# A change to a kernel

A Trainium2 kernel in Tile for eight cores. Each change is traced through the code before it is run; then its result is given, and at the end why.

## The inputs

From the reference program:

~~~python
D_MODEL = 1024
BATCH = 1
SEQ = 1024
DEPTH = 1
CHUNK = 64
D_MIX = D_MODEL
D_HGRN = D_MIX // 2
D_CONV = D_MIX - D_HGRN
HGRN_HEAD_DIM = 128
HGRN_HEADS = D_HGRN // HGRN_HEAD_DIM
CONV_WIDTH = 3
CONV_GROUPS = 8
EPS = 1e-6
IN_COLS = 4 * D_HGRN + 4 * D_CONV
kernel_name = "hgrn2_shortconv_parallel_hybrid"
_drawn_inputs = setup_float32
def setup_float32(seed: int = 0) -> dict:
    key = jax.random.key(0)
    ks = jax.random.split(key, 9)
    f32 = jnp.float32
    x = jax.random.normal(ks[0], (BATCH, SEQ, D_MODEL), f32)
    norm_gain = 1.0 + 0.02 * jax.random.normal(ks[1], (DEPTH, D_MODEL), f32)
    w_in = jax.random.normal(ks[2], (DEPTH, D_MODEL, IN_COLS), f32) * D_MODEL ** -0.5
    lb_logits = 1.0 + 0.1 * jax.random.normal(ks[3], (DEPTH + 1, D_HGRN), f32)
    conv_w = jax.random.normal(ks[4], (DEPTH, CONV_WIDTH, D_CONV), f32) * CONV_WIDTH ** -0.5
    hgrn_norm_gain = 1.0 + 0.02 * jax.random.normal(ks[5], (DEPTH, D_HGRN), f32)
    conv_norm_gain = 1.0 + 0.02 * jax.random.normal(ks[6], (DEPTH, D_CONV), f32)
    w_out = jax.random.normal(ks[7], (DEPTH, D_MIX, D_MODEL), f32) * D_MIX ** -0.5
    final_norm_gain = 1.0 + 0.02 * jax.random.normal(ks[8], (D_MODEL,), f32)
    return {"x": x, "norm_gain": norm_gain, "w_in": w_in, "lb_logits": lb_logits,
            "conv_w": conv_w, "hgrn_norm_gain": hgrn_norm_gain,
            "conv_norm_gain": conv_norm_gain, "w_out": w_out,
            "final_norm_gain": final_norm_gain}
def setup_float32(seed=0):
    import zlib
    import numpy as np
    out = dict(_drawn_inputs(seed))
    spreads = {}
    factors = {}
    for name, (base, spread) in spreads.items():
        noise = np.random.default_rng([zlib.crc32(name.encode()), seed]).standard_normal(out[name].shape)
        drawn = base * np.exp(spread * noise) if base else spread * noise
        out[name] = __import__('jax').numpy.asarray(drawn.astype(out[name].dtype))
    for name, factor in factors.items():
        out[name] = (out[name] * factor).astype(out[name].dtype)
    return out
def setup_inputs():
    return {k: jnp.asarray(v).astype(jnp.bfloat16) for k, v in setup_float32(0).items()}
~~~

## The kernel

This version passes the check below.

~~~python
import ml_dtypes
import numpy as np
import concourse.bass as bass
import concourse.tile as tile
from concourse import mybir
from concourse.kernels.custom_comms.operand import DstId, remote_transfer
from concourse.libnrt import (
    TRN2_NUM_CORES_PER_NODE,
    PhysicalAddress,
    get_dma_mask_from_physical,
    logical_to_physical_core_id,
)
NODE = TRN2_NUM_CORES_PER_NODE
FP = mybir.dt.float32
BF = mybir.dt.bfloat16
ACT = mybir.ActivationFunctionType
ALU = mybir.AluOpType
P = 128
T = 512
EPS = 1e-6
def input_shard_spec():
    heads = ("core_b", "hbm")
    return {
        "x": (None, "core_a", None),
        "lb_logits": (None, heads),
        "conv_w": (None, None, heads),
        "hgrn_norm_gain": (None, heads),
        "conv_norm_gain": (None, heads),
    }
def _peer(node, lg, rank):
    src = logical_to_physical_core_id(lg, node, trn_type="TRN2")
    dst = logical_to_physical_core_id(lg - lg % 8 + rank, node, trn_type="TRN2")
    pa = PhysicalAddress.from_phys(dst)
    return DstId(rid=pa.rid, pnc=pa.pnc), get_dma_mask_from_physical(src, dst)
def _pick(mask, taken, n):
    free = [e for e in range(16) if (mask & ~taken) >> e & 1][:n]
    assert len(free) == n
    return sum(1 << e for e in free)
def kernel(tc: tile.TileContext, ins: dict, outs: list) -> None:
    nc = tc.nc
    x = ins["x"][0]
    w_in = ins["w_in"][0]
    w_out = ins["w_out"][0]
    out = outs[0][0]
    eye = np.eye(P, dtype=np.float32)
    s = np.arange(P)
    tri = (s[:, None] % 64 <= s[None, :64]).astype(np.float32)
    blk = (s[:, None] // 64 == s[None, :] // 64).astype(np.float32) / 64.0
    ctab = nc.inline_tensor(np.concatenate([eye, tri, blk], axis=1).astype(ml_dtypes.bfloat16), name="ctab")
    with (
        tc.sbuf_pool(name="sb", bufs=1) as sb,
        tc.psum_pool(name="ps", bufs=8) as ps,
    ):
        def bank(shape, dt=FP, name="bank"):
            return ps.tile(shape, dt, name=name, tag="bank")
        E = mybir.EngineType
        ms = tc.manual_schedule(engines={E.Activation, E.PE, E.DVE, E.Pool})
        ms.__enter__()
        nc.scalar.preload_act_table_set("silu_and_others")
        xt = []
        h_t = nc.tensor.partition_id() % 4
        for m in range(4):
            xm = sb.tile([P, 1024], BF, name=f"x{m}")
            nc.sync.dma_start(out=xm[:], in_=x[m * P : (m + 1) * P, :])
            xt.append(xm)
        rows = sb.tile([16, P], BF, name="rows")
        cst = sb.tile([P, 320], BF, name="cst")
        warm = sb.tile([P, T], BF, name="warm")
        nc.vector.memset(rows[:], 0.0)
        nc.vector.memset(warm[:], 0.0)
        nc.scalar.dma_start(out=cst[:], in_=ctab[:, :])
        nc.scalar.dma_start(out=rows[0:8, :], in_=ins["norm_gain"][0].rearrange("(r c) -> r c", c=P))
        nc.scalar.dma_start(out=rows[10:12, :], in_=ins["lb_logits"][:, :])
        nc.gpsimd.dma_start(out=rows[8:9, :], in_=ins["hgrn_norm_gain"][:, :])
        nc.gpsimd.dma_start(out=rows[9:10, :], in_=ins["conv_norm_gain"][:, :])
        nc.gpsimd.dma_start(out=rows[12:15, :], in_=ins["conv_w"][0])
        ident = cst[:, 0:128]
        tri2 = cst[:, 128:192]
        blkones = cst[:, 192:320]
        pid = nc.sync.partition_id()
        h_s = pid % 4
        col = dict(q=0, f=1, i=2, za=3, u=4, b=5, c=6, zb=7)
        order = ["f", "i", "q", "u", "c", "b", "za", "zb"]
        w_v = w_in.rearrange("(k p) c -> p k c", p=P)
        W = {}
        for g in order:
            wg = sb.tile([P, 8, P], BF, name=f"w_{g}")
            nc.sync.dma_start(out=wg[:], in_=w_v[:, :, bass.ds(h_s * P + col[g] * 512, P)])
            W[g] = wg
        wo = sb.tile([P, 8, 1024], BF, name="wo")
        def load_wo(ab):
            for sl in range(4):
                row = ((h_g + sl) % 4) * P + ab * 512
                nc.gpsimd.dma_start(out=wo[:, 4 * ab + sl, :], in_=w_out[bass.ds(row, P), :])
        xr = sb.tile([P, 1024], BF, name="xr")
        nc.sync.dma_start(out=xr[:], in_=x[bass.ds(h_s * P, P), :])
        fg = sb.tile([P, 1024], BF, name="fg")
        nc.sync.dma_start(out=fg[:], in_=ins["final_norm_gain"][None, :].to_broadcast([P, 1024]))
        hh = sb.tile([P, 8, 2], BF, name="hh")
        s_in = sb.tile([P, P], BF, name="s_in")
        mix_in = [sb.tile([P, 3, P], BF, name=f"mix_in{i}") for i in range(2)]
        rb = sb.tile([P, 8, 1024], BF, name="rb")
        coll = tc.collective(
            replica_groups=[list(range(8))],
            shared_outs=[hh[:], s_in[:], mix_in[0][:], mix_in[1][:], rb[:]],
            sems=12,
        )
        cc = coll.__enter__()
        sem_x, sem_s = cc.sems[:2]
        sem_m = cc.sems[2:4]
        sem_o = [None] + list(cc.sems[4:11])
        sem_h = cc.sems[11]
        def arms():
            for arm in tc.SwitchCoreId([mybir.EngineType.Pool], n=4 * NODE):
                yield arm.node_id_4 & 1, arm.logical, arm.logical % 8
        zero = sb.tile([P, P], BF, name="zero")
        nc.gpsimd.memset(zero[:], 0.0)
        ones = sb.tile([P, P], BF, name="ones")
        nc.vector.memset(ones[:], 1.0 / P)
        unit = sb.tile([P, P], BF, name="unit")
        nc.vector.memset(unit[:], 1.0)
        nhalf = sb.tile([P, 1], FP, name="nhalf")
        nc.gpsimd.memset(nhalf[:], -0.5)
        epst = sb.tile([P, 1], FP, name="epst")
        nc.vector.memset(epst[:], EPS)
        reset = sb.tile([P, 2, P], BF, name="reset")
        nc.vector.memset(reset[:], 1.0)
        nc.vector.memset(reset[:, :, 0:1], 0.0)
        sc = sb.tile([P, 4, P], BF, name="sc")
        nc.vector.memset(sc[:], 0.0)
        par = sb.tile([P, 16], FP, name="par")
        lbd = sb.tile([P, 4], FP, name="lbd")
        nfb = sb.tile([P, 1], FP, name="nfb")
        gain_a, gain_b = par[:, 8:9], par[:, 9:10]
        fa, fb = lbd[:, 2:3], lbd[:, 3:4]
        cw = par[:, 12:15]
        hT = sb.tile([P, 8, T], BF, name="hT")
        ss = sb.tile([P, 8], FP, name="ss")
        rs = sb.tile([P, 4], FP, name="rs")
        diag = [sb.tile([P, P], BF, name=f"diag{m}") for m in range(4)]
        junk = [sb.tile([P, 1024], BF, name=f"junk{m}") for m in range(4)]
        hx = sb.tile([P, 8, 2], BF, name="hx")
        wb = bank([P, T])
        def spin(n):
            for _ in range(n):
                nc.tensor.matmul(wb[:], warm[:, 0:P], warm[:], start=True, stop=True)
        spin(3)
        CUT = 640
        def stat_act(m):
            nc.scalar.activation(junk[m][:, 0:CUT], xt[m][:, 0:CUT], ACT.Square, scale=1.0 / 32, accum_out=ss[:, m : m + 1])
        def stat_dve(m):
            nc.vector.scalar_tensor_tensor(
                junk[m][:, CUT:], xt[m][:, CUT:], 1.0 / 1024, xt[m][:, CUT:], ALU.mult, ALU.mult, accum_out=ss[:, m + 4 : m + 5])
        def stat_end(m):
            c = ss[:, m : m + 1]
            nc.vector.tensor_scalar(c, c, ss[:, m + 4 : m + 5], EPS, ALU.add, ALU.add)
            nc.gpsimd.tensor_tensor(rs[:, m : m + 1], c, nhalf[:], ALU.pow)
        def mkdiag(m):
            nc.vector.tensor_scalar(diag[m][:], ident, rs[:, m : m + 1], None, ALU.mult)
        pp = bank([P, 16], BF)
        def trans(tp, m):
            for k in range(8):
                nc.tensor.matmul(
                    tp[k // 2][:, k % 2, (m % 2) * P : (m % 2 + 1) * P], xt[m][:, k * P : (k + 1) * P], ident, start=True, stop=True)
        def evac_dve(pair, tp, j):
            sl = slice(pair * 256, (pair + 1) * 256)
            nc.vector.tensor_tensor(
                hT[:, 2 * j : 2 * j + 2, sl], tp[j][:], par[:, 2 * j : 2 * j + 2].unsqueeze(2).to_broadcast([P, 2, 256]), ALU.mult)
        def evac_act(pair, tp, j):
            sl = slice(pair * 256, (pair + 1) * 256)
            for i in range(2):
                k = 2 * j + i
                nc.scalar.activation(hT[:, k, sl], tp[j][:, i, :], ACT.Copy, scale=par[:, k : k + 1])
        th = sb.tile([P, T], FP, name="th")
        lf = sb.tile([P, T], FP, name="lf")
        kk = sb.tile([P, T], FP, name="kk")
        b = sb.tile([P, 4, P], FP, name="b")
        be = sb.tile([P, 4, P], FP, name="be")
        enb = sb.tile([P, T], FP, name="enb")
        eb = sb.tile([P, 4, P], FP, name="eb")
        kinv = sb.tile([P, T], BF, name="kinv")
        flat = lambda ap: ap.rearrange("p a c -> p (a c)")
        rsb = sb.tile([P, T], BF, name="rsb")
        tp0 = [bank([P, 2, 256]) for _ in range(4)]
        tp1 = [bank([P, 2, 256]) for _ in range(4)]
        for m in range(2):
            stat_act(m)
            stat_dve(m)
            stat_end(m)
            trans(tp0, m)
        nc.tensor.transpose(pp[:], rows[:], cst[0:16, 0:16])
        stat_act(2)
        stat_dve(2)
        nc.vector.tensor_copy(par[:], pp[:])
        evac_dve(0, tp0, 0)
        evac_act(0, tp0, 2)
        stat_end(2)
        mkdiag(0)
        evac_dve(0, tp0, 1)
        evac_act(0, tp0, 3)
        nc.vector.tensor_sub(lbd[:, 0:1], par[:, 10:11], par[:, 11:12])
        nc.scalar.activation(lbd[:, 1:2], lbd[:, 0:1], ACT.Tanh, scale=0.5)
        trans(tp1, 2)
        trans(tp1, 3)
        stat_dve(3)
        stat_act(3)
        mkdiag(1)
        stat_end(3)
        h_g = nc.gpsimd.partition_id() % 4
        load_wo(0)
        evac_dve(1, tp1, 0)
        evac_act(1, tp1, 2)
        evac_dve(1, tp1, 1)
        evac_act(1, tp1, 3)
        mkdiag(2)
        mkdiag(3)
        nc.vector.tensor_scalar(lbd[:, 2:3], lbd[:, 1:2], 0.25, 0.75, ALU.mult, ALU.add)
        nc.vector.tensor_scalar(lbd[:, 3:4], lbd[:, 1:2], -0.25, 0.25, ALU.mult, ALU.add)
        nc.vector.tensor_scalar(nfb[:], fb, -1.0, None, ALU.mult)
        rs_ps = [bank([P, 256]) for _ in range(2)]
        f_ps = [bank([P, 256]) for _ in range(2)]
        korder = [0, 1, 4, 5, 2, 3, 6, 7]
        def proj_f(hf):
            for k in korder:
                nc.tensor.matmul(f_ps[hf][:], W["f"][:, k, :], hT[:, k, hf * 256 : (hf + 1) * 256], start=(k == 0), stop=(k == 7))
        def rs_rows(hf):
            for m in (2 * hf, 2 * hf + 1):
                nc.tensor.matmul(rs_ps[hf][:, (m % 2) * P : (m % 2 + 1) * P], unit[:], diag[m][:], start=True, stop=True)
        def tanh_f(hf):
            sl = slice(hf * 256, (hf + 1) * 256)
            nc.vector.tensor_tensor(th[:, sl], f_ps[hf][:], rsb[:, sl], ALU.mult)
            nc.scalar.activation(th[:, sl], th[:, sl], ACT.Tanh, scale=0.5)
        def save_rs(hf):
            nc.scalar.copy(rsb[:, hf * 256 : (hf + 1) * 256], rs_ps[hf][:])
        v_ps = bank([P, 4, P])
        def proj_v(ms_):
            for m in ms_:
                for k in range(8):
                    nc.tensor.matmul(v_ps[:, m, :], hT[:, k, m * P : (m + 1) * P], W["i"][:, k, :], start=(k == 0), stop=(k == 7))
        proj_f(0)
        rs_rows(0)
        save_rs(0)
        for k in korder:
            nc.tensor.matmul(f_ps[1][:], W["f"][:, k, :], hT[:, k, 256:], start=(k == 0), stop=(k == 7))
            if k == 3:
                rs_rows(1)
        save_rs(1)
        tanh_f(0)
        proj_v(range(4))
        tanh_f(1)
        nc.vector.tensor_tensor(hx[:], hT[:, :, 510:512], rsb[:, 510:512].unsqueeze(1).to_broadcast([P, 8, 2]), ALU.mult)
        for node, lg, r in arms():
            dst, mask = _peer(node, lg, r ^ 4)
            cc.remote_dma_fused([remote_transfer(
                dst_ids=[dst], dma_engine_mask=_pick(mask, 0, 4), remote_sem=sem_x.sem,
                src=flat(hx[:]) if r < 4 else zero[:, 0:16], dst=flat(hh[:]))])
        hn = sb.tile([P, 8, T], BF, name="hn")
        for k in range(4):
            nc.gpsimd.tensor_tensor(hn[:, k, :], hT[:, k, :], rsb[:], ALU.mult)
        cc.wait_inc(sem_x, 4, acquire=[hh[:]])
        def proj_k(acc, g, ks, rhs):
            for k in ks:
                nc.tensor.matmul(acc, W[g][:, k, :], rhs(k), start=(k == 0), stop=(k == 7))
        def raw(k):
            return hT[:, k, :]
        def full(k):
            return hn[:, k, :]
        nc.scalar.preload_act_table_set("natural_log_exp_and_others")
        halves = [(slice(h * 256, (h + 1) * 256), slice(2 * h, 2 * h + 2)) for h in range(2)]
        for sl, s2 in halves:
            nc.scalar.activation(lf[:, sl], th[:, sl], ACT.Ln, bias=fa, scale=fb)
            nc.vector.tensor_scalar(kk[:, sl], th[:, sl], nfb[:], fb, ALU.mult, ALU.add)
        for k in range(4, 8):
            nc.vector.tensor_tensor(hn[:, k, :], hT[:, k, :], rsb[:], ALU.mult)
        v = sb.tile([P, 4, P], BF, name="v")
        for m in range(4):
            nc.scalar.activation(v[:, m, :], v_ps[:, m, :], ACT.Copy, scale=rs[:, m : m + 1])
        q_ps = bank([P, T])
        proj_k(q_ps[:], "q", range(8), raw)
        for sl, s2 in halves:
            nc.vector.tensor_tensor_scan(flat(b[:, s2, :]), flat(reset[:]), lf[:, sl], 0.0, ALU.mult, ALU.add)
            nc.vector.tensor_tensor(be[:, s2, :], b[:, s2, :], b[:, s2, 63:64].to_broadcast([P, 2, P]), ALU.subtract)
        for sl, s2 in halves:
            nc.scalar.activation(enb[:, sl], flat(be[:, s2, :]), ACT.Exp, scale=-1.0)
            nc.vector.tensor_mul(kinv[:, sl], kk[:, sl], enb[:, sl])
        nc.scalar.activation(flat(eb[:]), flat(be[:]), ACT.Exp)
        e63 = sb.tile([P, 4], FP, name="e63")
        nc.scalar.activation(e63[:], b[:, :, 63], ACT.Exp)
        u_p = bank([P, T])
        proj_k(u_p[:], "u", range(8), raw)
        c_p = bank([P, T])
        def proj_c(ks):
            for k in ks:
                nc.tensor.matmul(c_p[:], W["c"][:, k, :], hn[:, k, :], start=(k == 4), stop=(k == 3))
        proj_c([4])
        kT_ps = bank([P, 4, P], BF)
        for m in range(4):
            nc.tensor.transpose(kT_ps[:, m, :], kinv[:, m * P : (m + 1) * P], ident)
        proj_c([5, 6, 7, 0])
        kT = sb.tile([P, 4, P], BF, name="kT")
        nc.scalar.copy(kT[:], kT_ps[:])
        us = sb.tile([P, T + 2], BF, name="us")
        ur = sb.tile([P, T], FP, name="ur")
        nc.scalar.copy(ur[:], u_p[:])
        nc.gpsimd.tensor_tensor(us[:, 2:], ur[:], rsb[:], ALU.mult)
        ebr = sb.tile([P, T], FP, name="ebr")
        nc.vector.tensor_mul(ebr[:], flat(eb[:]), rsb[:])
        qd = sb.tile([P, 4, P], BF, name="qd")
        nc.vector.tensor_mul(flat(qd[:]), q_ps[:], ebr[:])
        G = sb.tile([P, 4], FP, name="G")
        nc.vector.tensor_mul(G[:, 0:3], eb[:, 0:3, 127], e63[:, 1:4])
        up = bank([P, 4, P])
        for m in range(4):
            nc.tensor.matmul(up[:, m, :], kT[:, m, :], v[:, m, :], start=True, stop=True)
        proj_c([1, 2, 3])
        X = [None]
        t0 = sb.tile([P, P], FP, name="t0")
        nc.vector.tensor_copy(t0[:], up[:, 0, :])
        tcur = t0[:]
        pf = sb.tile([P, 4], FP, name="pf")
        nc.gpsimd.tensor_copy(pf[:, 0:1], e63[:, 0:1])
        for m in range(3):
            xm = sb.tile([P, P], BF, name=f"X{m + 1}")
            tn = sb.tile([P, P], FP, name=f"t{m + 1}")
            nc.vector.scalar_tensor_tensor(tn[:], tcur, G[:, m : m + 1], up[:, m + 1, :], ALU.mult, ALU.add)
            nc.scalar.activation(xm[:], tcur, ACT.Copy, scale=G[:, m : m + 1])
            X.append(xm)
            tcur = tn[:]
            nc.gpsimd.tensor_tensor(pf[:, m + 1 : m + 2], pf[:, m : m + 1], G[:, m : m + 1], ALU.mult)
        s_end = sb.tile([P, P], BF, name="s_end")
        nc.vector.tensor_scalar(s_end[:], tcur, eb[:, 3, 127:128], None, ALU.mult)
        for node, lg, r in arms():
            dst, mask = _peer(node, lg, r ^ 4)
            cc.remote_dma_fused([remote_transfer(
                dst_ids=[dst], dma_engine_mask=_pick(mask, 0, 8), remote_sem=sem_s.sem,
                src=s_end[:] if r < 4 else zero[:], dst=s_in[:])])
        cc.wait_inc(sem_s, 8, acquire=[s_in[:]])
        sd_ps = bank([P, 4, 64])
        sf_ps = bank([64, 4, 64])
        for m in range(4):
            lo, hi = kinv[:, m * P : m * P + 64], kinv[:, m * P + 64 : (m + 1) * P]
            nc.tensor.matmul(sd_ps[0:64, m, :], lo, qd[:, m, 0:64], start=True, stop=True)
            nc.tensor.matmul(sd_ps[64:128, m, :], hi, qd[:, m, 64:], start=True, stop=True)
            nc.tensor.matmul(sf_ps[:, m, :], lo, qd[:, m, 64:], start=True, stop=True)
        nc.scalar.copy(sc[0:64, :, 64:], sf_ps[:])
        qf = sb.tile([P, 4, P], BF, name="qf")
        nc.gpsimd.tensor_tensor(qf[:], qd[:], pf[:].unsqueeze(2).to_broadcast([P, 4, P]), ALU.mult)
        load_wo(1)
        hal = bank([P, 2, 2])
        for gi, g in enumerate(("u", "c")):
            for k in range(8):
                nc.tensor.matmul(hal[:, gi, :], W[g][:, k, :], hh[:, k, :], start=(k == 0), stop=(k == 7))
        cu = sb.tile([P, T + 2], BF, name="cu")
        nc.vector.tensor_mul(cu[:, 2:], c_p[:], us[:, 2:])
        nc.vector.tensor_copy(us[:, 0:2], hal[:, 0, :])
        nc.vector.tensor_mul(cu[:, 0:2], hal[:, 1, :], us[:, 0:2])
        y1 = sb.tile([P, T], FP, name="y1")
        nc.scalar.activation(y1[:], cu[:, 0:T], ACT.Copy, scale=cw[:, 0:1])
        for lo in (0, 64):
            part = slice(lo, lo + 64)
            nc.vector.tensor_tensor(
                sc[part, :, part], sd_ps[part], tri2[part].unsqueeze(1).to_broadcast([64, 4, 64]), ALU.mult)
        y2 = sb.tile([P, T], FP, name="y2")
        nc.vector.scalar_tensor_tensor(y2[:], cu[:, 1 : T + 1], cw[:, 1:2], y1[:], ALU.mult, ALU.add)
        y3 = sb.tile([P, T], FP, name="y3")
        nc.vector.scalar_tensor_tensor(y3[:], cu[:, 2 : T + 2], cw[:, 2:3], y2[:], ALU.mult, ALU.add)
        b_p = bank([P, T])
        proj_k(b_p[:], "b", range(5), full)
        o_ps = bank([P, T])
        for m in range(4):
            nc.tensor.matmul(o_ps[:, m * P : (m + 1) * P], v[:, m, :], sc[:, m, :], start=(m == 0), stop=False, skip_group_check=True)
        for m in range(1, 4):
            nc.tensor.matmul(o_ps[:, m * P : (m + 1) * P], X[m][:], qd[:, m, :], start=False, stop=False, skip_group_check=True)
        proj_k(b_p[:], "b", range(5, 8), full)
        nc.tensor.matmul(o_ps[:], s_in[:], flat(qf[:]), start=False, stop=True, skip_group_check=True)
        sq_a = sb.tile([P, T], BF, name="sq_a")
        nc.scalar.activation(sq_a[:], o_ps[:], ACT.Square)
        yb = sb.tile([P, T], BF, name="yb")
        nc.vector.tensor_mul(yb[:], b_p[:], y3[:])
        sq_b = sb.tile([P, T], BF, name="sq_b")
        nc.vector.tensor_mul(sq_b[:], yb[:], yb[:])
        ms_p = [bank([P, T]) for _ in range(2)]
        zb_p = [bank([P, 256]) for _ in range(2)]
        def proj_zb(hf, ks):
            for k in ks:
                nc.tensor.matmul(
                    zb_p[hf][:], W["zb"][:, k, :], hn[:, k, hf * 256 : (hf + 1) * 256], start=(k == 0), stop=(k == 7))
        za_p = bank([P, T])
        proj_k(za_p[:], "za", range(1), full)
        nc.tensor.matmul(ms_p[0][:], ones[:], sq_a[:], start=True, stop=True)
        proj_k(za_p[:], "za", range(1, 4), full)
        nc.tensor.matmul(ms_p[1][:], blkones, sq_b[:], start=True, stop=True)
        proj_k(za_p[:], "za", range(4, 8), full)
        proj_zb(0, range(8))
        proj_zb(1, range(8))
        rn = [sb.tile([P, T], FP, name=f"rn{ab}") for ab in range(2)]
        on = [sb.tile([P, T], BF, name=f"on{ab}") for ab in range(2)]
        sz_b = sb.tile([P, T], BF, name="sz_b")
        mix = [sb.tile([P, T], BF, name=f"mix{h}") for h in range(2)]
        def send_mix(ab):
            for node, lg, r in arms():
                tr, taken = [], 0
                for slot in range(3):
                    j = (r - slot - 1) % 4
                    dst, mask = _peer(node, lg, (r & 4) + j)
                    m = _pick(mask, taken, 4)
                    taken |= m
                    tr.append(remote_transfer(
                        dst_ids=[dst], dma_engine_mask=m, remote_sem=sem_m[ab].sem,
                        src=mix[ab][:, j * P : (j + 1) * P], dst=mix_in[ab][:, slot, :]))
                cc.remote_dma_fused(tr)
        for ab in range(2):
            nc.scalar.activation(rn[ab][:], ms_p[ab][:], ACT.Ln, bias=epst[:])
            nc.scalar.activation(rn[ab][:], rn[ab][:], ACT.Exp, scale=-0.5)
        nc.vector.scalar_tensor_tensor(on[0][:], o_ps[:], gain_a, rn[0][:], ALU.mult, ALU.mult)
        nc.vector.scalar_tensor_tensor(on[1][:], yb[:], gain_b, rn[1][:], ALU.mult, ALU.mult)
        nc.scalar.preload_act_table_set("silu_and_others")
        sz_a = sb.tile([P, T], BF, name="sz_a")
        for hf in range(2):
            sl = slice(hf * 256, (hf + 1) * 256)
            nc.scalar.activation(sz_a[:, sl], za_p[:, sl], ACT.Silu)
            nc.vector.tensor_mul(mix[0][:, sl], on[0][:, sl], sz_a[:, sl])
        send_mix(0)
        for hf in range(2):
            sl = slice(hf * 256, (hf + 1) * 256)
            nc.scalar.activation(sz_b[:, sl], zb_p[hf][:], ACT.Silu)
            nc.vector.tensor_mul(mix[1][:, sl], on[1][:, sl], sz_b[:, sl])
        send_mix(1)
        nc.scalar.preload_act_table_set("natural_log_exp_and_others")
        pid_a = nc.scalar.partition_id()
        for ab in range(2):
            cc.wait_inc(sem_m[ab], 12, acquire=[mix_in[ab][:]])
        y = sb.tile([P, 1024], BF, name="y")
        yss = sb.tile([P, 9], FP, name="yss")
        yj = sb.tile([P, 1024], BF, name="yj")
        yo = sb.tile([P, 1024], BF, name="yo")
        cols = [slice(n * 256, (n + 1) * 256) for n in range(4)]
        acc = [bank([P, c.stop - c.start]) for c in cols]
        for a, c in zip(acc, cols):
            nc.tensor.matmul(a[:], ident, xr[:, c], start=True, stop=False)
        for ab in range(2):
            for a, c in zip(acc, cols):
                nc.tensor.matmul(a[:], mix[ab][:, bass.ds(h_t * P, P)], wo[:, 4 * ab, c], start=False, stop=False)
        for a, c in zip(acc, cols):
            for h in range(3):
                nc.tensor.matmul(a[:], mix_in[0][:, h, :], wo[:, 1 + h, c], start=False, stop=False)
        for n, (a, c) in enumerate(zip(acc, cols)):
            for h in range(3):
                nc.tensor.matmul(a[:], mix_in[1][:, h, :], wo[:, 5 + h, c], start=False, stop=(h == 2))
            nc.scalar.activation(yj[:, c], a[:], ACT.Square, accum_out=yss[:, n : n + 1])
        def gain(n):
            nc.vector.tensor_tensor(y[:, cols[n]], acc[n][:], fg[:, cols[n]], ALU.mult)
        gain(0)
        nc.vector.tensor_scalar(yss[:, 4:5], yss[:, 0:1], 1.0 / 1024, EPS, ALU.mult, ALU.add)
        gain(1)
        for n in (1, 2):
            nc.vector.scalar_tensor_tensor(yss[:, 4 + n : 5 + n], yss[:, n : n + 1], 1.0 / 1024, yss[:, 3 + n : 4 + n], ALU.mult, ALU.add)
        gain(2)
        gain(3)
        nc.scalar.activation(yss[:, 7:8], yss[:, 3:4], ACT.Ln, scale=1.0 / 1024, bias=yss[:, 6:7])
        nc.scalar.activation(yss[:, 8:9], yss[:, 7:8], ACT.Exp, scale=-0.5)
        lr = [slice(0, 512), slice(512, 1024)]
        for c in lr:
            nc.vector.tensor_scalar(yo[:, c], y[:, c], yss[:, 8:9], None, ALU.mult)
        ms.__exit__(None, None, None)
        for node, lg, r in arms():
            if r == 0:
                for c, sem in zip(lr, (sem_h, sem_o[1])):
                    cc.wait_inc(sem, 16, acquire=[rb[:, 1, c]])
                for k in range(2, 8):
                    cc.wait_inc(sem_o[k], 8 if k in (4, 5, 6) else 16, acquire=[rb[:, k, :]])
            else:
                hop = 3 if r == 7 else 0
                dst, mask = _peer(node, lg, hop)
                mask = _pick(mask, 0, 16 if r < 4 else 8)
                def send(src, to, sem):
                    cc.remote_dma_fused([remote_transfer(
                        dst_ids=[dst], dma_engine_mask=mask, remote_sem=sem.sem, src=src, dst=to)])
                if r == 1:
                    for c, sem in zip(lr, (sem_h, sem_o[r])):
                        send(yo[:, c], rb[:, r, c], sem)
                else:
                    send(yo[:], rb[:, r, :], sem_o[r])
                if r == 3:
                    cc.wait_inc(sem_o[7], 8, acquire=[rb[:, 7, :]])
                    send(rb[:, 7, :], rb[:, 7, :], sem_o[7])
        coll.__exit__(None, None, None)
        def store(eng, idx, k, c, src):
            eng.dma_start(out=out[k * P : (k + 1) * P, c], in_=src, cond=(idx == 0))
        full_row = slice(0, 1024)
        store(nc.sync, pid, 0, lr[0], yo[:, lr[0]])
        store(nc.scalar, pid_a, 0, lr[1], yo[:, lr[1]])
        for c in lr:
            store(nc.sync, pid, 1, c, rb[:, 1, c])
        for k in (2, 4, 5, 3, 6, 7):
            eng, idx = (nc.sync, pid) if k in (2, 3, 7) else (nc.scalar, pid_a)
            store(eng, idx, k, full_row, rb[:, k, :])
~~~

## The check

Each version is built for the chip and then run in the instruction-level simulator with its race detector on. The run must end, and the outputs must be finite and agree with the reference within bounds. A version can fail by a data race, a semaphore race, a deadlock, NaN or inf, wrong values, a read of memory that it has not written, or a refusal by the build. The simulator fills memory that was never written with NaN and refuses most reads of bytes that still belong to an earlier tile. Tile gives a tile its slot at its first write; tiles of one tag take their slots in the order in which the code first writes them, while other ready work may be reordered; a deadlock over slots is found when the kernel is built.

## Change 1, to the kernel above

~~~diff
--- before.py
+++ after.py
@@ -80,22 +80,17 @@
         pid = nc.sync.partition_id()
         h_s = pid % 4
         col = dict(q=0, f=1, i=2, za=3, u=4, b=5, c=6, zb=7)
-        order = ["f", "i", "q", "u", "c", "b", "za", "zb"]
         w_v = w_in.rearrange("(k p) c -> p k c", p=P)
-        W = {}
-        for g in order:
-            wg = sb.tile([P, 8, P], BF, name=f"w_{g}")
-            nc.sync.dma_start(out=wg[:], in_=w_v[:, :, bass.ds(h_s * P + col[g] * 512, P)])
-            W[g] = wg
+        W = {g: sb.tile([P, 8, P], BF, name=f"w_{g}") for g in col}
+        def load_w(g):
+            nc.sync.dma_start(out=W[g][:], in_=w_v[:, :, bass.ds(h_s * P + col[g] * 512, P)])
+        for g in ("f", "i", "q", "u", "c"):
+            load_w(g)
         wo = sb.tile([P, 8, 1024], BF, name="wo")
         def load_wo(ab):
             for sl in range(4):
                 row = ((h_g + sl) % 4) * P + ab * 512
                 nc.gpsimd.dma_start(out=wo[:, 4 * ab + sl, :], in_=w_out[bass.ds(row, P), :])
-        xr = sb.tile([P, 1024], BF, name="xr")
-        nc.sync.dma_start(out=xr[:], in_=x[bass.ds(h_s * P, P), :])
-        fg = sb.tile([P, 1024], BF, name="fg")
-        nc.sync.dma_start(out=fg[:], in_=ins["final_norm_gain"][None, :].to_broadcast([P, 1024]))
         hh = sb.tile([P, 8, 2], BF, name="hh")
         s_in = sb.tile([P, P], BF, name="s_in")
         mix_in = [sb.tile([P, 3, P], BF, name=f"mix_in{i}") for i in range(2)]
@@ -199,16 +194,14 @@
         evac_dve(0, tp0, 1)
         evac_act(0, tp0, 3)
         nc.vector.tensor_sub(lbd[:, 0:1], par[:, 10:11], par[:, 11:12])
-        nc.scalar.activation(lbd[:, 1:2], lbd[:, 0:1], ACT.Tanh, scale=0.5)
         trans(tp1, 2)
         trans(tp1, 3)
         stat_dve(3)
         stat_act(3)
+        nc.scalar.activation(lbd[:, 1:2], lbd[:, 0:1], ACT.Tanh, scale=0.5)
         mkdiag(1)
+        evac_dve(1, tp1, 0)
         stat_end(3)
-        h_g = nc.gpsimd.partition_id() % 4
-        load_wo(0)
-        evac_dve(1, tp1, 0)
         evac_act(1, tp1, 2)
         evac_dve(1, tp1, 1)
         evac_act(1, tp1, 3)
@@ -254,6 +247,13 @@
             cc.remote_dma_fused([remote_transfer(
                 dst_ids=[dst], dma_engine_mask=_pick(mask, 0, 4), remote_sem=sem_x.sem,
                 src=flat(hx[:]) if r < 4 else zero[:, 0:16], dst=flat(hh[:]))])
+        nc.vector.memset(W["b"][:, 0, 0:1], 0.0)
+        for g in ("b", "za", "zb"):
+            load_w(g)
+        xr = sb.tile([P, 1024], BF, name="xr")
+        nc.sync.dma_start(out=xr[:], in_=x[bass.ds(h_s * P, P), :])
+        fg = sb.tile([P, 1024], BF, name="fg")
+        nc.sync.dma_start(out=fg[:], in_=ins["final_norm_gain"][None, :].to_broadcast([P, 1024]))
         hn = sb.tile([P, 8, T], BF, name="hn")
         for k in range(4):
             nc.gpsimd.tensor_tensor(hn[:, k, :], hT[:, k, :], rsb[:], ALU.mult)
@@ -343,8 +343,10 @@
             nc.tensor.matmul(sd_ps[64:128, m, :], hi, qd[:, m, 64:], start=True, stop=True)
             nc.tensor.matmul(sf_ps[:, m, :], lo, qd[:, m, 64:], start=True, stop=True)
         nc.scalar.copy(sc[0:64, :, 64:], sf_ps[:])
+        h_g = nc.gpsimd.partition_id() % 4
         qf = sb.tile([P, 4, P], BF, name="qf")
         nc.gpsimd.tensor_tensor(qf[:], qd[:], pf[:].unsqueeze(2).to_broadcast([P, 4, P]), ALU.mult)
+        load_wo(0)
         load_wo(1)
         hal = bank([P, 2, 2])
         for gi, g in enumerate(("u", "c")):
@@ -386,9 +388,9 @@
                 nc.tensor.matmul(
                     zb_p[hf][:], W["zb"][:, k, :], hn[:, k, hf * 256 : (hf + 1) * 256], start=(k == 0), stop=(k == 7))
         za_p = bank([P, T])
-        proj_k(za_p[:], "za", range(1), full)
+        proj_k(za_p[:], "za", range(3), full)
         nc.tensor.matmul(ms_p[0][:], ones[:], sq_a[:], start=True, stop=True)
-        proj_k(za_p[:], "za", range(1, 4), full)
+        proj_k(za_p[:], "za", range(3, 4), full)
         nc.tensor.matmul(ms_p[1][:], blkones, sq_b[:], start=True, stop=True)
         proj_k(za_p[:], "za", range(4, 8), full)
         proj_zb(0, range(8))
~~~

### Trace

1. The hunks in order.
- Weight loads: `W` becomes a dict of eight `[P, 8, P]` tiles named `w_{g}`. `load_w(g)` issues the sync DMA, and only f, i, q, u, c load early. The early `xr` and `fg` tiles and loads leave.
- Statistics block: the lower-bound Tanh on ACT moves behind `stat_act(3)`. `evac_dve(1, tp1, 0)` moves ahead of `stat_end(3)` on DVE. `h_g` and `load_wo(0)` leave Pool here.
- After the first send: a one-element DVE memset of `W["b"]`, then sync loads of b, za, zb, `xr`, `fg`.
- After the score matmuls: `h_g` on Pool, then `load_wo(0)` beside `load_wo(1)`, behind `qf`.
- `za` matmul split: 1/3/4 becomes 3/1/4 around the two `ms_p` matmuls.
- No semaphore, PSUM tile or shape is added. The SBUF names and sizes stay the same, so space does not grow.

2. Names and coverage of `W`. `col` has the keys q, f, i, za, u, b, c, zb, the same eight as the old `order`. Early calls cover f, i, q, u, c; later calls cover b, za, zb: five plus three is eight, with no key loaded twice. `load_w` reads `h_s` and `w_v`, both bound above it. For zb the column start is h_s * 128 + 7 * 512, at most 384 + 3584 = 3968, ending at 4096 = IN_COLS. Could the later tile `b = sb.tile(...)` shadow the key `"b"`? No, the key is a string. Each name has its own tag with one slot, so no later weight reuses an earlier weight's slot.

3. First reads of the weights. `W["f"]` and `W["i"]` are read in `proj_f` and `proj_v`; "q" in its projection, "u" and "c" in their projections and in `hal`. All five have their loads near the top. `W["b"]` is first read at `proj_k(b_p[:], "b", range(5), full)`, "za" and "zb" after that. All three loads are written just after the first send, so every read has an earlier-written DMA on which Tile places a wait. `xr` is first read at `matmul(a[:], ident, xr[:, c], ...)` and `fg` in `gain(n)`, both near the end. None is read before its write.

4. The new memset. `nc.vector.memset(W["b"][:, 0, 0:1], 0.0)` writes one bf16 element on 128 partitions of SBUF; VectorE may write that, and it starts at offset 0 of the tile. Could its zero survive into k = 0, column 0? `load_w("b")` writes `W["b"][:]`, which overlaps the element, so it is a write after a write that Tile tracks: the DMA waits for DVE. The Trainium skill's DMA page says that a semaphore wait before a DMA is made by the issuing sequencer, so the DMA does not start until DVE has incremented. The element then gets its weight before PE reads it, since PE waits for the DMA.

5. Can that wait close a cycle? On DVE the memset follows `hx`, which needs `hT` and `rsb`. These come from the x loads, the constants, transposes, diagonals and `save_rs`. `proj_f` and `proj_v` before it need only `W["f"]` and `W["i"]`, loaded without waiting for the memset. No DVE instruction up to the memset reads b, za, zb, `xr` or `fg`. Sync therefore proceeds once DVE gets there. Sync is not in the `manual_schedule` engine set, so the za and zb loads might move ahead; they share no bytes with the memset and that does no harm.

6. DVE order in the statistics block. New order: `stat_dve(3)`, `mkdiag(1)`, `evac_dve(1, tp1, 0)`, `stat_end(3)`, `evac_dve(1, tp1, 1)`, `mkdiag(2)`, `mkdiag(3)`. Does the moved evacuation wait for something behind it? It needs `par`, copied earlier, and `tp1[0]`, filled by `trans(tp1, 2)` and `trans(tp1, 3)`. Those need `xt[2]`, `xt[3]`, `ident` and slots. First writes so far: `wb`, four `tp0`, `pp`, making six of eight; `tp1[0]` and `tp1[1]` take two. `tp1[2]` and `tp1[3]` need two releases: `wb` after the spins, `pp` after the `par` copy, `tp0` after its evacuations. On DVE `evac_dve(0, tp0, 0)` and `evac_dve(0, tp0, 1)` both precede, and on ACT `evac_act(0, ...)` both precede. No release lies behind the moved line, so no cycle arises.

7. `stat_end(3)` still follows `stat_act(3)` and `stat_dve(3)` in what it reads: `ss[:, 3]` and `ss[:, 7]`. Pool's pow gives `rs[:, 3]`, and `mkdiag(3)` comes later on DVE. That dependency still runs forward.

8. The Tanh. It reads `lbd[:, 0:1]`, written by the DVE subtraction, which precedes `stat_dve(3)` and does not wait for ACT's `stat_act(3)`. It writes `lbd[:, 1:2]`, read by DVE only after `mkdiag(3)`. On ACT it sits before `evac_act(1, ...)`; its only wait is on an earlier DVE instruction. DVE's `evac_dve(1, tp1, 0)` does not wait for ACT's later work. The active set is still silu, before the Ln/Exp preload, so its place in the table sequence is unchanged.

9. Pool and `h_g`. `load_wo` reads `h_g` only when called, and the assignment now comes before both calls. Has the move across `arms()` broken the register? The value is read after the first two switches and used straight away, with no switch between read and use. Rows for sl = 0..3 are ((h_g+sl)%4)*128 + ab*512: for ab = 0 at most 384..511, for ab = 1 at most 896..1023, within 1024 rows. Destinations are slots 0..3 and 4..7: disjoint.

10. Does the later `load_wo(0)` reach its readers? `wo[:, 0..3]` is first read in the acc matmuls, written after, so PE waits. Eight SWDGE DMAs now follow one another. At about 288 descriptors per 128-partition transfer, eight are about 2304 of 16 bytes, near 36 KiB. The rings take a carveout of 16 KiB per partition across 32 partitions, so descriptor space is ample. Pool reaches these lines after `cc.wait_inc(sem_s, 8, ...)`. That wait depends on the peer's send, which needs `s_end` or `zero`; neither reads `wo`, so no loop.

11. Sync control values. `h_s` is now used after a Pool switch. The switch names Pool only and sync's `pid` is not rewritten. `xr` gets rows h_s*128, at most 384..511 of 512.

12. Collective memory. The late loads run while remote DMAs may be in flight. Their destinations `W["b"]`, `W["za"]`, `W["zb"]`, `xr`, `fg` are not among `hh`, `s_in`, `mix_in`, `rb`, so no remote write shares their bytes. They are plain copies, not crossbar transposes, so the skill's hazard of transposes beside remote writes does not apply. Increment counts 4, 8, 12 and 16 are untouched.

13. The `za` split. The k order becomes 0,1,2 | 3 | 4..7: each k once, start at 0, stop at 7. First-write order stays `za_p`, `ms_p[0]`, `ms_p[1]`, `zb_p`. The `ms_p` groups have other banks, so their start flags clear nothing of `za_p`. `ms_p[0]` needs `sq_a` from ACT, which does not depend on `za_p`.

14. Weighing. No read lost its writer, and no wait points backward on any queue. The riskiest new access is the DVE memset under the weight DMA, which is closed by the overlapping write of `W["b"][:]` in `load_w`. The arithmetic is unchanged; only timing moves. The forecast is a pass.

Verdict before the run: it passes the check (chance of passing: 90 in 100).

### Result

The version passed the check.

## Why change 1 passed

A near version read memory that it had not written, or went out of bounds:

~~~text
concourse.bass_interp.WorkerFailure: Worker process crashed during simulation: 1 (exit code 1), 2 (exit code 1), 3 (exit code 1), 4 (exit code 1), 5 (exit code 1), 6 (exit code 1), 7 (exit code 1), 8 (exit code 1)
Worker 1 raised RuntimeError: Attempt to read data for sbuf tensor lbd_164 (id: 35) accessed memory that's uninitialized
(The other workers' errors are in this exception's `raised`, and on stderr.)
~~~

From that version to this one:

~~~diff
--- before.py
+++ after.py
@@ -194,10 +194,10 @@
         evac_dve(0, tp0, 1)
         evac_act(0, tp0, 3)
-        nc.scalar.activation(lbd[:, 1:2], lbd[:, 0:1], ACT.Tanh, scale=0.5)
+        nc.vector.tensor_sub(lbd[:, 0:1], par[:, 10:11], par[:, 11:12])
         trans(tp1, 2)
         trans(tp1, 3)
         stat_dve(3)
         stat_act(3)
-        nc.vector.tensor_sub(lbd[:, 0:1], par[:, 10:11], par[:, 11:12])
+        nc.scalar.activation(lbd[:, 1:2], lbd[:, 0:1], ACT.Tanh, scale=0.5)
         mkdiag(1)
         evac_dve(1, tp1, 0)
~~~

The fragile place is the lower-bound pair in the statistics block. `nc.vector.tensor_sub(lbd[:, 0:1], par[:, 10:11], par[:, 11:12])` is the only writer of the bytes that `nc.scalar.activation(lbd[:, 1:2], lbd[:, 0:1], ACT.Tanh, scale=0.5)` reads. Change 1 moves only the Tanh, behind `stat_act(3)`, and leaves the subtraction above `trans(tp1, 2)`. The subtraction is therefore still written first, and Tile gives ACT a wait on DVE.

The near version has the same two lines the other way round: the Tanh above `trans(tp1, 2)`, the subtraction below `stat_act(3)`. At the Tanh no earlier line had written `lbd`, so there was nothing to wait on. The workers that crashed are 1 to 8; worker 1's message names `lbd_164` as uninitialized, and these lines account for it (the message names only the tensor).

The deciding rule comes from the check's text and that message: a read of never-written memory can fail the check. Tile draws its waits from the accesses written earlier in the code, so a writer placed later cannot feed an earlier reader.

The reads whose loads moved also keep their writer in front: `load_w("b")` covers all of `W["b"][:]` before `proj_k(b_p[:], "b", range(5), full)`, and `load_wo(0)` precedes the `wo` reads.

On a chip. No chip run of this version is shown, and a pass in the simulator leaves that open.

The trace in hindsight. The forecast was right. Step 8 decided it: it placed the subtraction ahead of the Tanh, the order that the near version reverses. Step 10 is false in "Pool reaches these lines after `cc.wait_inc(sem_s, 8, ...)`. That wait depends on the peer's send": the call only declares 8 counts and holds no Pool instruction; later accesses of `s_in` wait, such as the `o_ps` matmul. Its conclusion, no loop, stands. Its sums recount: 8 times 288 is 2304 descriptors, 36 KiB. Step 14 named the `W["b"]` memset as riskiest; the near run shows the `lbd` order as the one that broke. The pass settles the slot order of step 6 and the register use of step 9 for the build and simulator.

To carry over. When a change moves a small setup write or its reader across other engines' work in a Tile kernel, check that the writer still stands above the reader in the written code, since a writer below it gives Tile nothing to wait on.
